# A change to a kernel

A Trainium2 kernel in raw Bass. Each change is traced through the code before it is run; then its result is given, and at the end why.

## The inputs

From the reference program:

~~~python
D_MODEL = 1024
BATCH = 1
SEQ = 128
DEPTH = 1
DEC_BATCH = 1
DEC_SEQ = 512
PAST_LEN = 128
GRID_W = 64
MLSTM_WIDTH = 1024
MLSTM_HEADS = 4
MLSTM_HEAD_DIM = MLSTM_WIDTH // MLSTM_HEADS
MLSTM_CHUNK = 64
S5_WIDTH = 512
S5_GROUP = 16
S5_GROUPS = S5_WIDTH // S5_GROUP
S5_STATE = 64
N_EXPERTS = 16
EXPERT_FF = 1536
CAPACITY_FACTOR = 2
N_DIRS = 2
N_MOD = 6
EPS = 1e-6
IN_SPLITS = [MLSTM_WIDTH, 2 * MLSTM_WIDTH, 3 * MLSTM_WIDTH, 4 * MLSTM_WIDTH,
             4 * MLSTM_WIDTH + 4 * MLSTM_HEADS,
             4 * MLSTM_WIDTH + 4 * MLSTM_HEADS + S5_WIDTH,
             4 * MLSTM_WIDTH + 4 * MLSTM_HEADS + S5_WIDTH + D_MODEL]
IN_COLS = 4 * MLSTM_WIDTH + 4 * MLSTM_HEADS + S5_WIDTH + 2 * D_MODEL
kernel_name = "hybrid_mlstm_s5_ec_diffusion_step"
~~~

The reference program's inputs, by name, type and shape:

~~~text
x_prompt: float32 [1, 128, 1024]
x_sample: float32 [1, 512, 1024]
state_mlstm_C: float32 [1, 1, 2, 4, 256, 256]
state_mlstm_n: float32 [1, 1, 2, 4, 256]
state_mlstm_m: float32 [1, 1, 2, 4]
state_s5_re: float32 [1, 1, 2, 32, 64]
state_s5_im: float32 [1, 1, 2, 32, 64]
c: float32 [1, 1024]
c_ctx: float32 [1024]
w_ada: float32 [1, 1024, 6144]
b_ada: float32 [1, 6144]
norm_mix: float32 [1, 1024]
norm_ffn: float32 [1, 1024]
w_in: float32 [1, 1024, 6672]
b_gate: float32 [1, 4, 4]
head_norm: float32 [1, 4, 256]
s5_a_re: float32 [1, 2, 32, 64]
s5_a_im: float32 [1, 2, 32, 64]
s5_log_dt: float32 [1, 2, 32]
s5_b_re: float32 [1, 32, 64, 16]
s5_b_im: float32 [1, 32, 64, 16]
s5_c_re: float32 [1, 2, 32, 16, 64]
s5_c_im: float32 [1, 2, 32, 16, 64]
s5_d: float32 [1, 512]
w_glu: float32 [1, 512, 512]
b_glu: float32 [1, 512]
w_pA: float32 [1, 1024, 1024]
w_pB: float32 [1, 512, 1024]
w_out: float32 [1, 1024, 1024]
w_router: float32 [1, 1024, 16]
b_router: float32 [1, 16]
w_e1: float32 [1, 16, 1024, 1536]
w_e3: float32 [1, 16, 1024, 1536]
w_e2: float32 [1, 16, 1536, 1024]
norm_final: float32 [1024]
~~~

## The kernel

This version passes the check below. Parts that the changes do not touch are left out, as marked.

~~~python
from contextlib import ExitStack
import numpy as np
import concourse.bass as bass
from concourse import mybir
F32 = mybir.dt.float32
F32R = mybir.dt.float32r
U32 = mybir.dt.uint32
I32 = mybir.dt.int32
ALU = mybir.AluOpType
ACT = mybir.ActivationFunctionType
AX = mybir.AxisListType
P = 128
D = 1024
KD = D // P
LAT, CTX = 512, 128
TOK = LAT + CTX
TH = TOK // 2
NT = TOK // P
H, DH = 4, 256
MW = H * DH
# ... lines 21 to 30 left out
NRAW = 3
NG, TJ, NJ = 4, 32, 3
# ... lines 33 to 40 left out
NSLOT = 3
# ... lines 42 to 49 left out
        self.eng, self.sem, self.n = eng, sem, 0
# ... lines 51 to 54 left out
def program(nc, ar, out):
    with ExitStack() as ctx:
        def sb(name, shape, dt=F32, stack=None):
            return (stack or ctx).enter_context(nc.sbuf_tensor(name, shape, dt))
        sems = {}
        def sem(name):
            if name not in sems:
                sems[name] = ctx.enter_context(nc.semaphore(name))
            return sems[name]
# ... lines 64 to 69 left out
        PS = [ctx.enter_context(nc.psum_tensor(f"bank{i}", [P, 512], F32)) for i in range(8)]
        par = sb("par", [P, PC_N])
        consts = sb("consts", [P, 3, P])
        ident, mask_f, mask_b = consts[:, 0, :], consts[:, 1, :], consts[:, 2, :]
# ... lines 74 to 77 left out
        xT = sb("xT", [P, KD, TOK])
        h_high = nc.alloc_sbuf_tensor_at("h_high", [P, KD, TOK], F32R, offset=xT_at)
# ... lines 80 to 85 stand in the diff
        gtab = spent[:, NT * E:NT * E + 2 * NRAW * KD].rearrange("p (w j k) -> p w j k", w=2, j=NRAW)
        hT_at = nc.sbuf_base
# ... lines 88 to 94 left out
        spare = place[:, 2 * NSLOT:3 * NRAW].rearrange("p x n -> p (x n)")
# ... lines 96 to 114 left out
        UNITS = 18
        def chunk_end(c):
            return UNITS * (c // 4) + ((4, 8, 13, 18)[c % 4] if c < 4 * H else (4, 6)[c - 4 * H])
# ... lines 118 to 121 left out
        def chunk_of(memory, c):
            if c < 4 * H:
                x, n, at = memory[:, 2 * (c % 4 // 2):2 * (c % 4 // 2) + 2], 512, 256 * (c % 2)
            else:
                x, n, at = memory[:, 0:2], 384, 256 * (c % 2)
            return x.rearrange("p x n -> p (x n)")[:, 0:KD * n].rearrange("p (k n) -> p k n", k=KD)[:, :, at:min(at + 256, n)]
# ... lines 128 to 151 left out
        landed, before, per_slot, last_in = [], [], [0] * (NSLOT + 1), [None] * (NSLOT + 1)
# ... lines 153 to 194 left out
        def act_ada(act, c, bank):
            act.wait_ge(sem("ada_done"), c + 1)
            act.activation(adar[:, c % 2, :], PS[bank][:, :], ACT.Copy).then_inc(sem("ada_row"), 1)
# ... lines 198 to 256 left out
        def act_modulate(act, n, dst, ks=range(KD)):
            for k in ks:
# ... lines 259 to 261 left out
                act.activation(dst[:, k, 0:LAT], sq[:, k % 2, 0:LAT], ACT.Identity,
                               scale=gain[:, n, k, 0:1], bias=modT[:, 24 * n + k, 0:1])
                act.activation(dst[:, k, LAT:TOK], sq[:, k % 2, LAT:TOK], ACT.Identity,
                               scale=gain[:, n, k, 1:2],
                               bias=modT[:, 24 * n + k, 1:2]).then_inc(sem("modulated"), 1)
# ... lines 267 to 287 left out
        with ExitStack() as st:
# ... lines 289 to 319 left out
            def _(act):
# ... lines 321 to 326 left out
                a(act.activation(t5[:, 0, :], s5p[:, 2, :], ACT.Exp))
                act.wait_ge(sem("s5_step"), 1)
                a(act.activation(t5[:, 3, :], t5[:, 1, :], ACT.Exp))
                act.activation(rho[:], t5[:, 1, :], ACT.Exp, scale=float(L)).then_inc(sem("s5_curve"), 1)
                act.wait_ge(sem("s5_step"), 2)
                a(act.activation(t5[:, 4, :], t5[:, 2, :], ACT.Sin))
                act.activation(t5[:, 5, :], t5[:, 2, :], ACT.Sin, scale=0.5).then_inc(sem("s5_curve"), 1)
# ... lines 334 to 355 left out
            def _(dve):
# ... lines 357 to 407 left out
                dve.tensor_reduce(sel4[:], ident.rearrange("p (g x) -> p x g", g=4)[:, 0:16, :], AX.X,
# ... lines 409 to 441 left out
        CB = W[:, 0, 0:2048].rearrange("p (r g x) -> p r g x", r=2, g=QG)
# ... lines 443 to 448 stand in the diff
            sp.wait_ge(sem(f"u_out{m % 2}"), 16 * (m // 2 + 1))
# ... lines 450 to 486 left out
        with ExitStack() as st:
# ... lines 488 to 533 left out
            def _(act):
                a = chain(act, "act")
                act.wait_ge(sem("gate_abs"), 1)
                a(act.activation(gt, gt, ACT.Exp, scale=-1.0))
                act.activation(gt, gt, ACT.Ln, bias=1.0).then_inc(sem("gate_ln"), 1)
                def out_u(m):
# ... lines 540 to 543 left out
                    act.activation(dst[:, 0:JL, :], PS[2 + m % 2][:, :].rearrange("p (j i) -> p j i", i=L), ACT.Copy)
                    act.activation(dst[:, JL:J, :], PS[4 + m % 2][:, 0:CTX].rearrange("p (j i) -> p j i", i=L),
                                   ACT.Copy).then_inc(sem("u_copied"), 1)
# ... lines 547 to 594 left out
        with ExitStack() as st:
# ... lines 596 to 598 left out
            CAo = spare[:, 4096:6144].rearrange("p (r g x) -> p r g x", r=2, g=QG)
# ... lines 600 to 602 left out
            T = sb("T", [P, QG, P], F32, st)
# ... lines 604 to 731 left out
            def _(act):
# ... lines 733 to 736 left out
                def turned_coefficients(q, r):
                    for b in range(2):
                        act.wait_ge(sem("cb_turned"), 4 * q + 2 * r + b + 1)
                        act.activation(CT[:, r, 4 * b:4 * b + 4, :].rearrange("p g j -> p (g j)"),
                                       PS[2 + b][:], ACT.Copy).then_inc(sem("ct_copied"), 1)
                def additions(q, r):
                    if q and r == 0:
                        act.wait_ge(sem("xp_copied"), q)
                    for b in range(2):
# ... lines 746 to 748 left out
                        act.activation(V[F, r, gg, 1:JL + 1], src[F, :, 0:JL], ACT.Copy)
                        act.activation(V[F, r, gg, JL + 2:NS_], src[F, :, JL:J], ACT.Copy)
                        act.activation(V[B, r, gg, 1:JL + 1], src[B, :, 0:JL][:, :, ::-1], ACT.Copy)
                        act.activation(V[B, r, gg, JL + 2:NS_], src[B, :, JL:J][:, :, ::-1],
                                       ACT.Copy).then_inc(sem("v_copied"), 1)
# ... lines 754 to 756 left out
                for d in range(2):
                    act.activation(R[:, 2 + d, 0:LAT], negM[:, d, 0:LAT], ACT.Exp, bias=gpar[:, 4 + d:5 + d])
                    ins = act.activation(R[:, 4 + d, :], cum[:, d, :], ACT.Exp, scale=-1.0)
# ... lines 760 to 762 left out
                for q in range(NQ):
# ... lines 764 to 766 left out
                    for x in range(4):
                        act.activation(Kt[:, x:QG:4, :],
                                       PS[6][32 * x:32 * x + GC, 0:2 * (2 * L - 1) * GC].rearrange("p (s n) -> p s n", s=2),
                                       ACT.Copy).then_inc(sem("lags_copied"), 1)
# ... lines 771 to 775 left out
                    for r in range(2):
                        dst = CAo[:, r].rearrange("p g (i c) -> p g i c", c=GC)
                        act.activation(dst[F], CA[F, r, :, 1:L + 1, :], ACT.Copy)
                        ins = act.activation(dst[B], CA[B, r, :, 0:L, :], ACT.Copy)
# ... lines 780 to 789 left out
                    for b in range(2):
                        act.wait_ge(sem("s5_y_done"), 2 * q + b + 1)
                        c0 = (QG * q + 4 * b) * GC
                        act.activation(zC[:, :, c0:c0 + 4 * GC].rearrange("p i (g c) -> p g i c", c=GC),
                                       PS[b][0:J, :].rearrange("p (g i c) -> p g i c", g=4, i=L),
                                       ACT.Copy).then_inc(sem("z_copied"), 1)
# ... lines 796 to 799 left out
            def _(dve):
# ... lines 801 to 803 left out
                for q in range(NQ):
# ... lines 805 to 833 left out
                    v(dve.tensor_tensor(kd[:], bc(s5d[:, g].unsqueeze(2), [GC, QG, GC]),
                                        bc(ident[0:GC, 0:GC].unsqueeze(1), [GC, QG, GC]), ALU.mult))
# ... lines 836 to 882 left out
        haT = spare[:, 0:KD * TOK].rearrange("p (k t) -> p k t", k=KD)
        with ExitStack() as st:
            qk = sb("qk", [P, 2, 4, TOK], F32, st)
            vt = sb("vt", [P, 2, NT, DH + 1], F32, st)
            og = sb("og", [P, 2, NT, DH], F32, st)
            PW = LAT * 5 // 2 + CTX
            Pm = sb("Pm", [P, 2, PW], F32, st)
            negMd = sq
            Qs = rsb[:, 0:2 * (DH + 1)].rearrange("p (b n) -> p b n", b=2)
            nd = sb("nd", [P, 2, DH + 1], F32, st)
            rr = sb("rr", [P, 2], F32, st)
            hacc = sb("hacc", [P, NT, DH], F32, st)
            junk = sb("junk", [P, DH], F32, st)
# ... lines 896 to 904 stand in the diff
            wgl = qk[:, 1].rearrange("p m t -> p (m t)")[:, 0:4 * SW].rearrange("p (k n) -> p k n", k=4)
# ... lines 906 to 912 stand in the diff
                sp.dma_start(wgl.rearrange("p k n -> p (k n)"), ar["w_glu"]).then_inc(sem("wglu_in"), 16)
                sp.dma_start(wr[:].rearrange("p k e -> p (k e)"), ar["w_router"]).then_inc(sem("wr_in"), 16)
                load_weights(sp, CH_H + 2)
                for h in range(H):
# ... lines 917 to 919 left out
                    for d in range(2):
                        sp.dma_start(C0[:, 2 * d:2 * d + 2, :], Cn[h, d]).then_inc(sem("c0_in"), 16)
                    load_weights(sp, CH_H + 2 * h + 4)
                load_weights(sp, CH_M + NSLOT)
# ... lines 924 to 938 stand in the diff
            @block.tensor
            def _(pe):
                def bank_free(u):
                    if u >= 3:
                        pe.wait_ge(sem("proj_copied"), u - 2)
                def turn_z(b):
                    if b >= 4:
                        pe.wait_ge(sem("z_in"), b - 3)
                    for i in range(4):
                        mm = pe.transpose(PS[4 + b % 4][:, i * J:(i + 1) * J],
                                          zC[:, 4 * (b % 2) + i, (b // 2) * P:(b // 2 + 1) * P], ident[0:J, 0:J])
# ... lines 950 to 976 left out
                def project_tokens(c, u):
                    pe.wait_ge(sem("split_low"), KD + c + 1)
                    high, low = chunk_high(c), chunk_low(c)
                    for t in range(NT):
                        bank_free(u)
                        tt = slice(t * P, (t + 1) * P)
                        for k in range(KD):
                            pe.matmul(PS[u % 3][:, 0:DH], h_high[:, k, tt], high[:, k, :], start=(k == 0), stop=False)
                            pe.matmul(PS[u % 3][:, 0:DH], h_high[:, k, tt], low[:, k, :], start=False, stop=False)
                            mm = pe.matmul(PS[u % 3][:, 0:DH], h_low[:, k, tt], high[:, k, :], start=False,
# ... lines 987 to 989 left out
                def proj_qk(h):
                    project_features(4 * h, UNITS * h)
                    project_features(4 * h + 1, UNITS * h + 4)
                def proj_vo(h):
                    project_tokens(4 * h + 2, UNITS * h + 8)
                    project_tokens(4 * h + 3, UNITS * h + 13)
# ... lines 996 to 1002 stand in the diff
                        pe.wait_ge(sem("glu_sig"), 4)
# ... lines 1004 to 1008 left out
                    pe.wait_ge(sem("proj_copied"), UNITS * h + 8)
                    for s in range(NT):
# ... lines 1011 to 1014 left out
                        for k in range(2):
                            if s < 4:
                                mm = pe.matmul(PS[6 + s % 2][:, :], qk[:, b, 2 + k, s * P:(s + 1) * P],
                                               qk[:, b, k, 0:LAT], start=(k == 0), stop=(k == 1))
                            else:
                                mm = pe.matmul(PS[5][:, 2 * P:3 * P], qk[:, b, 2 + k, LAT:TOK],
                                               qk[:, b, k, LAT:TOK], start=(k == 0), stop=(k == 1))
                        mm.then_inc(sem("scores_done"), 1)
                def values(h):
                    b = h % 2
                    pe.wait_ge(sem("p_ready"), NT * (h + 1))
                    pe.wait_ge(sem("proj_copied"), UNITS * h + 13)
                    if h == 0:
                        pe.wait_ge(sem("sel_ready"), 2)
                    pe.wait_ge(sem("c0_in"), 32 * (h + 1))
                    for n in range(10):
# ... lines 1031 to 1033 left out
                        if t < 4:
                            for k in range(2):
                                pe.matmul(PS[6 + d][:, 0:DH + 1], qk[:, b, k, t * P:(t + 1) * P],
# ... lines 1037 to 1040 left out
                        for s in ss:
# ... lines 1042 to 1044 left out
                                o = OFF[d][s] + (t - s if d == 0 else t) * P
                            mm = pe.matmul(PS[3 + d][:, 0:DH + 1], Pm[:, d, o:o + P], vt[:, b, s, :],
# ... lines 1047 to 1057 stand in the diff
                        for f in range(2):
                            for t in range(n):
# ... lines 1060 to 1072 stand in the diff
                    glu(m)
                pe.wait_ge(sem("split_low"), KD)
                proj_qk(0)
                proj_vo(0)
                for h in range(H):
# ... lines 1078 to 1080 left out
                    else:
                        project_features(4 * H, UNITS * H)
# ... lines 1083 to 1085 left out
                    else:
                        project_features(4 * H + 1, UNITS * H + 4)
                    turn(h)
            @block.scalar
            def _(act):
                a = chain(act, "act")
                def glu_sigmoid(m):
# ... lines 1093 to 1096 left out
                    act.activation(sg[:, m % 2, 0:LAT], PS[4 + m % 2][:, :], ACT.Sigmoid, bias=b)
                    act.activation(sg[:, m % 2, LAT:TOK], PS[6 + m % 2][:, 0:CTX], ACT.Sigmoid,
                                   bias=b).then_inc(sem("glu_sig"), 1)
                def round_weights(c):
                    if c < NCH:
                        have_weights(act, chunk_piece(c))
                        if c >= 2:
# ... lines 1104 to 1109 stand in the diff
                        act.wait_ge(sem("units_done"), u + 1)
                        act.activation(qk[:, h % 2, m, t], PS[u % 3][:, 0:TH], ACT.Copy,
                                       scale=DH ** -0.5 if m < 2 else 1.0).then_inc(sem("proj_copied"), 1)
                        if j % 4 == 0:
                            round_weights(4 * h + j // 4 + 1)
                def out_vo(h):
                    for j in range(2 * NT):
                        u = UNITS * h + 8 + j
                        act.wait_ge(sem("units_done"), u + 1)
                        if j < NT:
                            act.activation(vt[:, h % 2, j, 0:DH], PS[u % 3][:, 0:DH],
                                           ACT.Copy).then_inc(sem("proj_copied"), 1)
                        else:
                            act.activation(og[:, h % 2, j - NT, :], PS[u % 3][:, 0:DH],
                                           ACT.Sigmoid).then_inc(sem("proj_copied"), 1)
# ... lines 1125 to 1130 stand in the diff
                        act.activation(qk[:, 0, j // 2, j % 2 * TH:(j % 2 + 1) * TH], PS[u % 3][:, 0:TH],
                                       ACT.Sigmoid).then_inc(sem("proj_copied"), 1)
                        if j == 0:
                            round_weights(NCH - 1)
                def decays(h):
                    act.wait_ge(sem("negmd_ready"), h + 1)
                    for s in range(NT):
                        for d in range(2):
                            col = colT[:, s, d, h:h + 1]
# ... lines 1140 to 1146 stand in the diff
                            ins = act.activation(Pm[:, d, dg:dg + P], negMd[:, d, s * P:(s + 1) * P], ACT.Exp, bias=col)
                            if d == 0 and s < 3:
                                ins = act.activation(Pm[:, d, o + P:o + (4 - s) * P], PS[3][:, (s + 1) * P:LAT],
                                                     ACT.Exp, bias=col)
                            if d == 1 and s > 0:
                                ins = act.activation(Pm[:, d, o:o + s * P], PS[4][:, 0:s * P], ACT.Exp, bias=col)
                        ins.then_inc(sem("decay_ready"), 1)
                def inter(h):
                    for n in range(8):
# ... lines 1156 to 1159 left out
                        act.activation(Qs[:, d, :], PS[6 + d][:, 0:DH + 1], ACT.Copy,
                                       scale=colT[:, t, 2 + d, h:h + 1]).then_inc(sem("inter_ready"), 1)
# ... lines 1162 to 1164 left out
                def finish(h):
                    for r, bank in enumerate((5, 3, 4)):
                        act.wait_ge(sem("h_turned"), 3 * h + r + 1)
                        w = 256 if r < 2 else P
                        for f in range(2):
# ... lines 1170 to 1180 stand in the diff
                    act.activation(h_high[:, k, :], hT[:, k, :], ACT.Copy).then_inc(sem("split_high"), 1)
                round_weights(0)
# ... lines 1183 to 1203 left out
            def _(dve):
# ... lines 1205 to 1209 left out
                def weigh(h):
                    dve.wait_ge(sem("m_spread"), h + 1)
                    for d, mask in enumerate((mask_f, mask_b)):
                        dve.tensor_tensor(negMd[:, d, 0:LAT].rearrange("p (s t) -> p s t", s=4),
                                          PS[3 + d][:, :].rearrange("p (s t) -> p s t", s=4),
                                          bc(mask.unsqueeze(1), [P, 4, P]), ALU.add)
                        ins = dve.tensor_tensor(negMd[:, d, LAT:TOK], PS[5][:, d * P:(d + 1) * P], mask, ALU.add)
# ... lines 1217 to 1229 left out
                def combine(h):
                    for n in range(10):
                        t, d = n // 2, n % 2
                        dve.wait_ge(sem("pv_done"), 10 * h + n + 1)
                        if t < 4:
                            dve.wait_ge(sem("inter_ready"), 8 * h + n + 1)
                            dve.tensor_tensor(nd[:, d, :], PS[3 + d][:, 0:DH + 1], Qs[:, d, :],
                                              ALU.add).then_inc(sem("nd_ready"), 1)
                        else:
                            dve.tensor_copy(nd[:, d, :], PS[3 + d][:, 0:DH + 1]).then_inc(sem("nd_ready"), 1)
# ... lines 1240 to 1242 left out
                        v(dve.scalar_tensor_tensor(rr[:], nd[:, :, DH], -1.0, nd[:, :, DH], ALU.mult, ALU.max))
# ... lines 1244 to 1246 left out
                        v(dve.tensor_scalar(x, nd[:, 0, 0:DH], rr[:, 0:1], None, ALU.mult))
                        v(dve.scalar_tensor_tensor(x, nd[:, 1, 0:DH], rr[:, 1:2], x, ALU.mult, ALU.add))
                        dve.wait_ge(sem("proj_copied"), UNITS * h + 13 + t + 1)
                        v(dve.tensor_tensor(x, x, og[:, h % 2, t, :], ALU.mult))
                        v(dve.scalar_tensor_tensor(junk[:], x, 1.0, x, ALU.mult, ALU.mult, accum_out=ssq[:, t:t + 1]))
                def finish(h):
                    v(dve.tensor_scalar(ssq[:], ssq[:], 1.0 / DH, EPS, ALU.mult, ALU.add))
# ... lines 1254 to 1256 left out
                        ins = dve.tensor_scalar(hacc[:, t, :], hacc[:, t, :], rs5[:, t:t + 1], None, ALU.mult)
                    ins.then_inc(sem("hn_ready"), 1)
# ... lines 1259 to 1268 stand in the diff
                    dve.tensor_copy(dst, PS[4 + b % 4][:, 0:4 * J].rearrange("p (i j) -> p i j", i=4)
                                    ).then_inc(sem("z_in"), 1)
# ... lines 1271 to 1280 left out
                dve.memset(vt[:, :, :, DH:DH + 1], 1.0).then_inc(sem("sel_ready"), 1)
# ... lines 1282 to 1296 left out
                dve.tensor_copy(negM_parts[64:64 + H], rest).then_inc(sem("sel_ready"), 1)
# ... lines 1298 to 1313 left out
        ring_tail = []
        def ring(n):
# ... lines 1316 to 1318 left out
            return ring_tail[0][:, s - len(SLOTS), :]
# ... lines 1320 to 1323 left out
        def load_piece(sp, n):
            name, e, c = moe_pieces[n]
            sp.dma_start(ring(n), ar["w_e" + name[1]][e, c]).then_inc(sem(f"part_in{n % NR}"), 16)
        with ExitStack() as st:
# ... lines 1328 to 1353 left out
            def _(sp):
# ... lines 1355 to 1369 left out
                for n in range(3):
                    load_piece(sp, n)
                sp.wait_ge(sem("parts_ready"), ends["O0"])
                load_piece(sp, 3)
                sp.wait_ge(sem("parts_ready"), ends["O1"])
                load_piece(sp, 4)
            @block.tensor
            def _(pe):
# ... lines 1378 to 1429 left out
                for n, (rows, width, at) in enumerate(((hT[:, 5, :], E, 0), (hT[:, 6, :], 1, NT * E))):
                    pe.wait_ge(sem("presum" if n == 0 else "squares"), 4 if n == 0 else 2 * KD + 1)
                    for t in range(NT):
                        pe.matmul(PS[5][:, at + width * t:at + width * t + width], rows[:, t * P:(t + 1) * P],
                                  pick[:, 0:width], start=True, stop=True)
            @block.scalar
            def _(act):
                for n, (kind, m, k) in enumerate(steps):
# ... lines 1438 to 1443 left out
                    act.activation(a_h[:, n % RING, :], a_raw, ACT.Copy)
                    act.activation(w_h[:, n % RING, 0:width], w_raw, ACT.Copy).then_inc(sem("high_ready"), 1)
# ... lines 1446 to 1456 left out
                act.activation(hT[:, 6, 0:LAT], PS[2][:, :], ACT.Copy)
                act.activation(hT[:, 6, LAT:TOK], PS[3][:, 0:CTX], ACT.Copy).then_inc(sem("squares"), 1)
            @block.gpsimd
            def _(pool):
# ... lines 1461 to 1463 left out
                for w, table in ((0, gain[:, 1]), (1, modT[:, 24:32, :])):
                    for g in range(NG):
                        for b in range(4):
                            to, at = slice(TJ * g, TJ * g + TJ), slice(TJ * b, TJ * b + TJ)
                            for s, j in ((0, slice(0, 2)), (1, slice(2, 3))):
                                v(pool.tensor_copy(gtab[to, w, j, b:KD:4],
                                                   bc(table[at, 2 * g:2 * g + 2, s].unsqueeze(1), [TJ, j.stop - j.start, 2])))
# ... lines 1471 to 1479 left out
            def _(dve):
# ... lines 1481 to 1510 left out
                for n in range(len(steps)):
# ... lines 1512 to 1516 left out
                    if n == 2:
                        dve.wait_ge(sem("shift_done"), 1)
                        for s in range(2):
                            ins = dve.tensor_scalar(cdiag[:, s, :], ident[0:E, 0:E], PS[7][0:E, s:s + 1], float(D),
# ... lines 1521 to 1548 left out
        gvr = sb("gvr", [P, NJ, E], F32, moe)
        gidx = sb("gidx", [CAP, E], I32, moe)
        gidxc = sb("gidxc", [CAPC, 1], I32, moe)
        gidx4 = sb("gidx4", [P, NJ, E], I32, moe)
        ring_tail.append(sb("ring_tail", [P, NR - len(SLOTS), PIECE], F32, moe))
# ... lines 1554 to 1567 left out
        topv = sb("topv", [E, NJ, NG, TJ], F32, moe)
        topf = sb("topf", [E, NJ, NG, TJ], F32, moe)
        gcol = sb("gcol", [P, 1], F32, moe)
        rows = hT[:].rearrange("p k t -> p (k t)")
        xe = sb("xe", [P, 2, NJ, D // NG], F32, moe)
        ys = rows[0:CAP, 2 * D:4 * D].rearrange("p (b d) -> p b d", b=2)
        x = rows[:, 0:2 * NJ * KD * TJ].rearrange("p (b j k c) -> p b j k c", b=2, j=NJ, k=KD)
        h2q = ar["h2"].rearrange("t (q d) -> (t q) d", q=NG)
        sl = sq[:].rearrange("p a b -> p (a b)")[:, 0:NJ * FC].rearrange("p (j f) -> p j f", j=NJ)
        hid = xflat[:, 1536:1536 + NJ * FC].rearrange("p (j f) -> p j f", j=NJ)
        hidT = xflat[:, 2688:2688 + 2 * NJ * FC].rearrange("p (b j f) -> p b j f", b=2, j=NJ)
# ... lines 1579 to 1584 left out
        def x2_row(t):
            return xrow[:, t, :] if t < 2 else ring_tail[0][:, 4, (t - 2) * D:(t - 1) * D]
        def scaled_row(t):
# ... lines 1588 to 1594 stand in the diff
                if t:
                    sp.wait_ge(sem("pool_step"), 3 + t)
# ... lines 1597 to 1612 stand in the diff
            v(pool.memset(topf[:], 0.0))
            for g in range(NG):
# ... lines 1615 to 1617 left out
            for t in range(1, NT):
                pool.wait_ge(sem("row_taken"), RAW_AT[t])
# ... lines 1620 to 1622 left out
        def route_tensor(pe):
            def turn_x2(t):
                if t >= 2:
                    pe.wait_ge(sem("row_taken"), RAW_AT[t - 2])
                for k in range(KD):
# ... lines 1628 to 1633 stand in the diff
            for t in range(NT):
# ... lines 1635 to 1642 stand in the diff
                    for b in range(2):
                        o = 256 * s + P * b
# ... lines 1645 to 1650 stand in the diff
                mm = pe.transpose(PS[5][:, E * j:E * j + E], topf[:, j].rearrange("e g t -> e (g t)"), ident[0:E, 0:E])
            mm.then_inc(sem("route_turned"), 1)
            for j in range(NJ):
                pe.matmul(PS[4][TJ * j:TJ * j + TJ, 0:E], topf[:, j, 0, :], ident[0:E, 0:E], start=True, stop=True)
            pe.wait_ge(sem("route_step"), 6)
            for j in range(NJ):
# ... lines 1657 to 1662 stand in the diff
                if t == 0:
                    for x in range(2):
                        ins = act.activation(scaled_row(t)[:, x * 512:(x + 1) * 512], PS[X2_BANK[t] + x][:, :], ACT.Copy,
                                             scale=rsc[:, t:t + 1])
                    ins.then_inc(sem("row_taken"), 1)
# ... lines 1668 to 1673 stand in the diff
            act.activation(rs[:, 0:1], meanw[:, 0:1], ACT.Exp)
            act.wait_ge(sem("route_step"), 2)
# ... lines 1676 to 1681 stand in the diff
            act.wait_ge(sem("pool_step"), 3)
            spread_g = lambda ap: bc(ap.unsqueeze(1), [E, NG, CAPC])
# ... lines 1684 to 1692 stand in the diff
            dve.reciprocal(rsc[:], rsc[:]).then_inc(sem("route_step"), 1)
            v(dve.memset(PS[4][64:96, P:2 * P], -1.0))
# ... lines 1695 to 1733 left out
            dve.tensor_scalar(gidx4[:].rearrange("p j e -> p (j e)"), PS[5][:, 0:NJ * E], 4.0, gcol[:, 0:1], ALU.mult,
                              ALU.add).then_inc(sem("gidx_ready"), 1)
            dve.wait_ge(sem("route_turned"), 4)
            dve.tensor_copy(gvr[:].rearrange("p j e -> p (j e)"), PS[4][:, E:(NJ + 1) * E])
            dve.tensor_copy(gidxc[:], PS[4][CAPL:CAP, E - 1:E])
            dve.tensor_copy(gidx[:], PS[4][0:CAP, 0:E]).then_inc(sem("gidx_ready"), 1)
        def experts_sync(sp):
            for n in range(AHEAD_MOE, len(moe_pieces)):
                sp.wait_ge(sem("piece_used"), n - NR + 1)
                load_piece(sp, n)
        def experts_gpsimd(pool):
            def gather(e):
                if e >= 2:
                    pool.wait_ge(sem("x_turned"), e - 1)
                for j in range(NJ):
# ... lines 1749 to 1778 left out
        def experts_tensor(pe):
            def have_piece(n):
                pe.wait_ge(sem(f"part_in{n % NR}"), parts_before(n % NR) + 16 * (n // NR + 1))
            def up(name, e, bank):
                for c in range(4):
# ... lines 1784 to 1786 left out
                    for k in range(2):
                        for j in range(NJ):
# ... lines 1789 to 1795 left out
            def down(e):
# ... lines 1797 to 1800 left out
                for js in ((0,), (1,), (2,)) if last else (range(NJ),):
# ... lines 1802 to 1814 left out
                        if not last:
                            mm.then_inc(sem("piece_used"), 1)
# ... lines 1817 to 1822 stand in the diff
                    pe.wait_ge(sem("silu_ready"), e)
                up("w1", e, 0)
# ... lines 1825 to 1830 left out
        def experts_scalar(act):
            for e in range(E):
# ... lines 1833 to 1835 left out
                for j in range(NJ):
# ... lines 1837 to 1839 left out
        def experts_vector(dve):
            v = chain(dve, "dve")
            def take_y(e):
                if e >= 2:
                    dve.wait_ge(sem(f"y_out{e % 2}"), 16 * (e // 2))
                for j in range(NJ):
# ... lines 1846 to 1860 left out
                    if j == NJ - 1 or (e + 1 == E and j == 1):
                        ins.then_inc(sem("y_ready"), 1)
            def turn_x(e):
                dve.wait_ge(sem(f"xe_in{e % 2}"), 16 * NJ * (e // 2 + 1))
# ... lines 1865 to 1868 left out
                gw_, sh_ = (bc(gtab[:, w].rearrange("p j k -> p (j k)").unsqueeze(2), [P, NJ * KD, TJ]) for w in range(2))
# ... lines 1870 to 1874 left out
            for e in range(E):
# ... lines 1876 to 1881 left out
                for j in range(NJ):
# ... lines 1883 to 1892 left out
        def end_sync(sp):
# ... lines 1894 to 1900 left out
                sp.dma_start(mt[:, t, :], ar["moe"][t * P:(t + 1) * P, :]).then_inc(sem(f"part_in{t}"), 16)
            for t in range(NT):
# ... lines 1903 to 1910 stand in the diff
                act.activation(rs[:, t:t + 1], ss[:, t:t + 1], ACT.Sqrt).then_inc(sem("rms_row"), 1)
            act.wait_ge(sem("y_out0"), 16 * E // 2)
# ... lines 1913 to 1977 left out
def kernel(**inputs):
# ... lines 1979 to 1981 left out
    col = lambda a, n: np.asarray(a).reshape(n, P).T
    both = lambda a: np.concatenate([a, a], 0)
# ... lines 1984 to 1986 left out
    arrays["par"] = np.concatenate([
        _feature_major(c2).reshape(P, 16), col(i["b_ada"][0], 48), col(i["norm_mix"][0], 8), col(i["norm_ffn"][0], 8),
        col(i["norm_final"], 8), col(i["head_norm"][0].reshape(-1), 8), col(i["b_glu"][0], 4),
# ... lines 1990 to 1994 left out
    at = _feature_major(_positions())
    arrays["pos"] = np.concatenate([at[:, 0:4, ::GRID_W].reshape(P, -1), at[:, 4:8, 0:GRID_W].reshape(P, -1)], 1)
# ... lines 1997 to 2005 left out
    arrays["Cn"] = np.concatenate([i["state_mlstm_C"][0, 0], i["state_mlstm_n"][0, 0][..., None]], -1)
# ... lines 2007 to 2011 left out
    arrays["w_qk"] = np.stack([_rows_of(side(C_Q, C_K, DH, h)) for h in range(H)])
    arrays["w_vo"] = np.stack([_rows_of(side(C_V, C_O, DH, h)) for h in range(H)])
# ... lines 2014 to 2027 left out
    ar = {k: nc.dram_tensor(k + "_dram", a.shape, mybir.dt.from_np(a.dtype), kind="ExternalInput").ap()
          for k, a in arrays.items()}
# ... lines 2030 to 2034 left out
    shapes = {"y": (TOK, D), "Cn": (2, H, DH, DH + 1), "m": (2, H), "s5": (2, P, GN)}
# ... lines 2036 to 2039 left out
    Cn = np.asarray(r["out_Cn"])
    s5 = np.asarray(r["out_s5"]).reshape(2, 2, SP_, GN).transpose(0, 1, 3, 2)
    full = lambda a: np.ascontiguousarray(a)[None, None]
    return (np.ascontiguousarray(y[LAT:])[None], np.ascontiguousarray(y[:LAT])[None], full(Cn[..., :DH]),
            full(Cn[..., DH]), full(np.asarray(r["out_m"])), full(s5[0]), full(s5[1]))
~~~

## The check

Each version is built for the chip and then run in the instruction-level simulator with its race detector on. The run must end, and the outputs must be finite and agree with the reference within bounds. A version can fail by a data race, a semaphore race, a deadlock, NaN or inf, wrong values, a read of memory that it has not written, or a refusal by the build. The simulator fills memory that was never written with NaN and refuses most reads of bytes that still belong to an earlier tile.

## Change 1, to the kernel above

~~~diff
--- before.py
+++ after.py
@@ -80,6 +80,7 @@
         rsb = sb("rsb", [P, TOK])
         sq = sb("sq", [P, 2, TOK])
         gpar = sb("gpar", [H, 6])
+        wk = sb("wk", [P, H, 2])
         wr = sb("wr", [P, KD, E])
         spent = wr[:].rearrange("p k e -> p (k e)")
         cst = spent[:, 0:NT * E].rearrange("p (t e) -> p t e", t=NT)
@@ -443,6 +444,7 @@
         CT = W[:, 0, 2048:4096].rearrange("p (r g x) -> p r g x", r=2, g=QG)
         t8 = hbT[:].rearrange("p a b -> p (a b)")[:, 0:2 * QG * (L + 1) * GC].rearrange("p (x g m) -> p x g m", x=2, g=QG)
         ud = ar["u"].rearrange("(m g c) (i j) -> m i c g j", m=4, c=GC, i=L)
+        kept = ar["u"].rearrange("(p h) t -> p h t", h=H)
         def turn_u(sp, m):
             sp.wait_ge(sem("u_copied"), m + 1)
             sp.dma_start(ar["u"][m * P:(m + 1) * P, :], sq[:, m % 2, :]).then_inc(sem(f"u_out{m % 2}"), 16)
@@ -896,9 +898,6 @@
             ssq = sb("ssq", [P, NT], F32, st)
             rs5 = sb("rs5", [P, NT], F32, st)
             C0 = sb("C0", [P, 4, DH + 1], F32, st)
-            wk = sb("wk", [P, 2], F32, st)
-            kw = spare[:, KD * TOK:KD * TOK + 2 * DH].rearrange("p (d n) -> p d n", d=2)
-            Co = sb("Co", [P, 4, DH + 1], F32, st)
             sel_at = 2 * NSLOT * 2048 + KD * TOK + 2 * DH
             selH = place_r[:].rearrange("p x n -> p (x n)")[0:96, sel_at:sel_at + H * P].rearrange("p (h n) -> p h n", h=H)
             zT = Pm[:].rearrange("p d n -> p (d n)")[:, 0:4 * TOK].rearrange("p (m t) -> p m t", m=4)
@@ -906,7 +905,6 @@
             sg = vt[:, 1].rearrange("p t n -> p (t n)")[:, 0:2 * TOK].rearrange("p (b t) -> p b t", b=2)
             block = st.enter_context(nc.Block())
             Cn = ar["Cn"].rearrange("d h (k p) n -> h d p k n", p=P)
-            Cout = out["Cn"].rearrange("d h (k p) n -> h d p k n", p=P)
             OFF = {0: [0, 512, 896, 1152], 1: [0, 128, 384, 768]}
             @block.sync
             def _(sp):
@@ -924,15 +922,16 @@
                 sp.wait_ge(sem("proj_copied"), UNITS * H + 2 * (NU - NU_S5))
                 sp.dma_start(ar["gates"][NU - 1], qk[:, 0, NU - 1 - NU_S5, :]
                              ).then_inc(sem("gate_last"), 16)
-                sp.wait_ge(sem("co_ready"), 4 * H)
-                for d in range(2):
-                    sp.dma_start(Cout[H - 1, d], Co[:, 2 * d:2 * d + 2, :]).then_inc(sem("c_last"), 16)
             @block.gpsimd
             def _(pool):
-                for h in range(H - 1):
-                    pool.wait_ge(sem("co_ready"), 4 * (h + 1))
-                    for d in range(2):
-                        pool.dma_start(Cout[h, d], Co[:, 2 * d:2 * d + 2, :]).then_inc(sem("c_out"), 16)
+                pool.wait_ge(sem("sel_ready"), 1)
+                for h in range(H):
+                    if h:
+                        pool.wait_ge(sem("kept_out"), 32 * h)
+                    pool.wait_ge(sem("proj_copied"), UNITS * h + 13)
+                    pool.dma_start(kept[:, h, 0:DH].rearrange("p (k t) -> p k t", k=2),
+                                   qk[:, h % 2, 2:4, LAT:TOK]).then_inc(sem("kept_out"), 16)
+                    pool.dma_start(kept[:, h, DH:2 * DH + 1], vt[:, h % 2, 4, :]).then_inc(sem("kept_out"), 16)
                 for u in range(NU_S5, NU - 1):
                     pool.wait_ge(sem("proj_copied"), UNITS * H + 2 * (u - NU_S5) + 2)
                     pool.dma_start(ar["gates"][u], qk[:, 0, u - NU_S5, :]).then_inc(sem(f"gate_out{u % 2}"), 16)
@@ -996,7 +995,6 @@
                 def scores(h):
                     b = h % 2
                     if h:
-                        pe.wait_ge(sem("co_ready"), 4 * h)
                         pe.wait_ge(sem("ha_ready"), 3 * h)
                     else:
                         pe.wait_ge(sem("sel_ready"), 1)
@@ -1047,11 +1045,6 @@
                                            start=(s == ss[0]), stop=(s == ss[-1]))
                         mm.then_inc(sem("pv_done"), 1)
                 def turn(h):
-                    b = h % 2
-                    pe.wait_ge(sem("proj_copied"), UNITS * (h + 1) + (16 if h + 1 < H else 4))
-                    for k in range(2):
-                        mm = pe.transpose(PS[0][:, k * P:(k + 1) * P], qk[:, b, 2 + k, LAT:TOK], ident)
-                    mm.then_inc(sem("k_turned"), 1)
                     pe.wait_ge(sem("hn_ready"), h + 1)
                     for r, bank in enumerate((5, 3, 4)):
                         n = 2 if r < 2 else 1
@@ -1060,13 +1053,6 @@
                                 o = (f * n + t) * P
                                 mm = pe.transpose(PS[bank][:, o:o + P], hacc[:, 2 * r + t, f * P:(f + 1) * P], ident)
                         mm.then_inc(sem("h_turned"), 1)
-                    pe.wait_ge(sem("kw_ready"), h + 1)
-                    for n in range(4):
-                        d, k = n // 2, n % 2
-                        if n >= 2:
-                            pe.wait_ge(sem("co_ready"), 4 * h + n - 1)
-                        pe.matmul(PS[6 + k][:, 0:DH + 1], kw[:, d, k * P:(k + 1) * P], vt[:, b, 4, :], start=True,
-                                  stop=True).then_inc(sem("c_done"), 1)
                 for b in range(8):
                     turn_z(b)
                 for m in range(4):
@@ -1104,6 +1090,8 @@
                             act.wait_ge(sem("units_done"), chunk_end(c - 2))
                         act.activation(chunk_high(c), chunk_raw(c), ACT.Copy).then_inc(sem("split_high"), 1)
                 def out_qk(h):
+                    if h >= 2:
+                        act.wait_ge(sem("kept_out"), 32 * (h - 1))
                     for j in range(8):
                         m, t = j // 2, slice(j % 2 * TH, (j % 2 + 1) * TH)
                         u = UNITS * h + j
@@ -1125,6 +1113,7 @@
                         if j % NT == 0:
                             round_weights(4 * h + j // NT + 3)
                 def out_gate(first, last):
+                    act.wait_ge(sem("kept_out"), 32 * (H - 1))
                     for j in range(first, last):
                         u = UNITS * H + j
                         act.wait_ge(sem("units_done"), u + 1)
@@ -1140,7 +1129,7 @@
                             if s == 4:
                                 act.activation(Pm[:, d, PW - CTX:PW], negMd[:, d, LAT:TOK], ACT.Exp, bias=col)
                                 at = TOK - 1 if d == 0 else LAT
-                                ins = act.activation(wk[:, d:d + 1], negMd[:, d, at:at + 1], ACT.Exp, bias=col)
+                                ins = act.activation(wk[:, h, d:d + 1], negMd[:, d, at:at + 1], ACT.Exp, bias=col)
                                 continue
                             o = OFF[d][s]
                             dg = o if d == 0 else o + s * P
@@ -1170,11 +1159,6 @@
                             ins = act.activation(haT[:, 2 * h + f, r * 256:r * 256 + w], PS[bank][:, f * w:(f + 1) * w],
                                                  ACT.Copy, scale=par[:, PC_HN + 2 * h + f:PC_HN + 2 * h + f + 1])
                         ins.then_inc(sem("ha_ready"), 1)
-                    if h:
-                        act.wait_ge(sem("c_out"), 32 * h)
-                    for n in range(4):
-                        act.wait_ge(sem("c_done"), 4 * h + n + 1)
-                        act.activation(Co[:, n, :], PS[6 + n % 2][:, 0:DH + 1], ACT.Copy).then_inc(sem("co_ready"), 1)
                 act.wait_ge(sem("gate_out0"), 16 * 7)
                 act.wait_ge(sem("gate_out1"), 16 * 6)
                 for k in range(KD):
@@ -1259,10 +1243,6 @@
                     if h + 1 < H:
                         split_weights(4 * h + 7)
                         split_weights(4 * h + 8)
-                    dve.wait_ge(sem("k_turned"), h + 1)
-                    for d in range(2):
-                        ins = dve.tensor_scalar(kw[:, d, :], PS[0][:, 0:2 * P], wk[:, d:d + 1], None, ALU.mult)
-                    ins.then_inc(sem("kw_ready"), 1)
                 for b in range(8):
                     dve.wait_ge(sem("z_turned"), b + 1)
                     dst = zT[:, b // 2, :].rearrange("p (j i) -> p i j", i=L)[:, 4 * (b % 2):4 * (b % 2) + 4, :]
@@ -1588,7 +1568,19 @@
             return rows[:, t * D:(t + 1) * D]
         X2_BANK = (2, 6, 2, 6, 2)
         RAW_AT = (2, 3, 4, 5, 6)
+        kv = ring_tail[0][:, 3, 0:H * (2 * DH + 1)].rearrange("p (h n) -> p h n", h=H)
+        kw = [ring_tail[0][:, 3, 2052:2564], ring_tail[0][:, 2, 2056:2568]]
+        Co = ring_tail[0][:, 2, 0:2056].rearrange("p (b n f) -> p b n f", b=2, n=4)
+        Cout = out["Cn"].rearrange("d h (k p) n -> h d p k n", p=P)
         def route_sync(sp):
+            def store_memory(h):
+                sp.wait_ge(sem("co_ready"), 4 * h + 4)
+                if h:
+                    sp.wait_ge(sem("c_out"), 32 * h)
+                for d in range(2):
+                    sp.dma_start(Cout[h, d], Co[:, h % 2, 2 * d:2 * d + 2, :]).then_inc(sem("c_out"), 16)
+            sp.wait_ge(sem("kept_out"), 32 * H)
+            sp.dma_start(kv, kept[:, :, 0:2 * DH + 1]).then_inc(sem("kv_in"), 16)
             for n in (5, 6):
                 load_piece(sp, n)
             for t in range(NT):
@@ -1597,16 +1589,21 @@
                 else:
                     sp.wait_ge(sem("row_taken"), 1)
                 sp.dma_start(ar["h2"][t * P:(t + 1) * P, :], scaled_row(t)).then_inc(sem("h2_out"), 16)
-            load_piece(sp, 7)
             sp.wait_ge(sem("x2_turned"), NT)
             sp.dma_start(nfin, ar["nfin"]).then_inc(sem("nfin_in"), 16)
-            sp.wait_ge(sem("xe_in0"), 16 * NJ)
-            load_piece(sp, 8)
             sp.wait_ge(sem("row_taken"), RAW_AT[-1])
             for t in range(NT):
                 sp.dma_start(ar["moe"][t * P:(t + 1) * P, :], x2_row(t)).then_inc(sem("xrow_out"), 16)
+            for h in range(2):
+                store_memory(h)
+            sp.wait_ge(sem("xe_in0"), 16 * NJ)
             sp.wait_ge(sem("xrow_out"), 16 * NT)
             load_piece(sp, 9)
+            for h in range(2, H):
+                store_memory(h)
+            sp.wait_ge(sem("c_out"), 32 * H)
+            for n in (7, 8):
+                load_piece(sp, n)
         def route_gpsimd(pool):
             v = chain(pool, "pool")
             pool.memset(topv[:], 0.0)
@@ -1628,6 +1625,21 @@
                     mm = pe.transpose(PS[X2_BANK[t] + k // 4][:, (k % 4) * P:(k % 4 + 1) * P],
                                       xT[:, k, t * P:(t + 1) * P], ident)
                 mm.then_inc(sem("x2_turned"), 1)
+            def turn_keys(h):
+                if h:
+                    pe.wait_ge(sem("kw_ready"), h)
+                else:
+                    pe.wait_ge(sem("kv_in"), 16)
+                for k in range(2):
+                    mm = pe.transpose(PS[3][:, k * P:(k + 1) * P], kv[:, h, k * P:(k + 1) * P], ident)
+                mm.then_inc(sem("k_turned"), 1)
+            def memory(h):
+                pe.wait_ge(sem("kw_ready"), h + 1)
+                for n in range(4):
+                    if 4 * h + n >= 2:
+                        pe.wait_ge(sem("co_ready"), 4 * h + n - 1)
+                    pe.matmul(PS[7 * (n % 2)][:, 0:DH + 1], kw[h % 2][:, n * P:(n + 1) * P], kv[:, h, DH:2 * DH + 1],
+                              start=True, stop=True).then_inc(sem("c_done"), 1)
             turn_x2(0)
             turn_x2(1)
             pe.wait_ge(sem("route_step"), 3)
@@ -1635,8 +1647,12 @@
                 o = TJ * (t // 2)
                 mm = pe.matmul(PS[4][o:o + TJ, (t % 2) * P:(t % 2 + 1) * P], lgp[:, t, :], ident, start=True, stop=True)
             mm.then_inc(sem("route_turned"), 1)
-            for t in range(2, NT):
-                turn_x2(t)
+            turn_x2(2)
+            turn_keys(0)
+            turn_x2(3)
+            turn_keys(1)
+            turn_x2(4)
+            memory(0)
             pe.wait_ge(sem("lg_exp"), 3)
             for g in range(NG):
                 for s in range(2):
@@ -1645,6 +1661,7 @@
                         mm = pe.matmul(PS[1][TJ * g:TJ * g + TJ, o:o + P], spread[:, 2 * g + b, s, :], ident,
                                        start=True, stop=True)
             mm.then_inc(sem("route_turned"), 1)
+            memory(1)
             pe.wait_ge(sem("route_step"), 5)
             pe.wait_ge(sem("lg_exp"), 5)
             for j in range(NJ):
@@ -1657,6 +1674,10 @@
                 mm = pe.transpose(PS[4][:, E + E * j:2 * E + E * j], topv[:, j].rearrange("e g t -> e (g t)"),
                                   ident[0:E, 0:E])
             mm.then_inc(sem("route_turned"), 1)
+            turn_keys(2)
+            turn_keys(3)
+            memory(2)
+            memory(3)
         def route_scalar(act):
             def take_x2(t):
                 act.wait_ge(sem("x2_turned"), t + 1)
@@ -1668,6 +1689,20 @@
                 for x in range(2):
                     ins = act.activation(x2_row(t)[:, x * 512:(x + 1) * 512], PS[X2_BANK[t] + x][:, :], ACT.Copy)
                 ins.then_inc(sem("row_taken"), 1)
+            def weigh_keys(h):
+                act.wait_ge(sem("k_turned"), h + 1)
+                if h >= 2:
+                    act.wait_ge(sem("c_done"), 4 * h - 4)
+                for d in range(2):
+                    ins = act.activation(kw[h % 2][:, d * DH:(d + 1) * DH], PS[3][:, 0:DH], ACT.Copy, scale=wk[:, h, d:d + 1])
+                ins.then_inc(sem("kw_ready"), 1)
+            def take_memory(h):
+                if h >= 2:
+                    act.wait_ge(sem("c_out"), 32 * (h - 1))
+                for n in range(4):
+                    act.wait_ge(sem("c_done"), 4 * h + n + 1)
+                    act.activation(Co[:, h % 2, n, :], PS[7 * (n % 2)][:, 0:DH + 1], ACT.Copy
+                                   ).then_inc(sem("co_ready"), 1)
             act.wait_ge(sem("route_step"), 1)
             act.activation(rsc[:], rsc[:], ACT.Sqrt).then_inc(sem("lg_exp"), 1)
             act.wait_ge(sem("lg_exp"), 1)
@@ -1676,6 +1711,8 @@
             act.activation(lg[:], lg[:], ACT.Exp).then_inc(sem("lg_exp"), 1)
             for t in range(NT):
                 take_x2(t)
+                if t in (2, 3):
+                    weigh_keys(t - 2)
             act.activation(spread[:], bc(modT[:, 40:48, :].unsqueeze(3), [P, KD, 2, TJ]), ACT.Copy
                            ).then_inc(sem("lg_exp"), 1)
             act.wait_ge(sem("route_step"), 4)
@@ -1684,9 +1721,15 @@
             act.activation(topv[:, 2, :, 0:CAPC], spread_g(partv[64:64 + E, 0:CAPC]), ACT.Copy).then_inc(sem("lg_exp"), 1)
             act.activation(topf[:, 2, :, 0:CAPC], spread_g(parti[64:64 + E, 0:CAPC]), ACT.Copy,
                            bias=float(LAT)).then_inc(sem("lg_exp"), 1)
+            take_memory(0)
             act.wait_ge(sem("route_turned"), 2)
             act.activation(gate2.rearrange("p s d -> p (s d)"), PS[1][:, :], ACT.Copy
                            ).then_inc(sem("lg_exp"), 1)
+            take_memory(1)
+            weigh_keys(2)
+            weigh_keys(3)
+            take_memory(2)
+            take_memory(3)
         def route_vector(dve):
             v = chain(dve, "dve")
             v(dve.tensor_scalar(rsc[:], PS[5][:, NT * E:NT * E + NT], EPS, None, ALU.add))
@@ -1817,6 +1860,7 @@
                     if last:
                         mm.then_inc(sem("piece_used"), 1)
             pe.wait_ge(sem("lg_exp"), 6)
+            pe.wait_ge(sem("co_ready"), 4 * H)
             for e in range(E):
                 pe.wait_ge(sem("x_turned"), e + 1)
                 if e:
@@ -1903,8 +1947,6 @@
                 sp.wait_ge(sem("y_done"), t + 1)
                 sp.dma_start(out["y"][t * P:(t + 1) * P, :], mt[:, t, :]).then_inc(sem("out_done"), 16)
             sp.wait_ge(sem("out_done"), 16 * NT)
-            sp.wait_ge(sem("c_out"), 32 * (H - 1))
-            sp.wait_ge(sem("c_last"), 32)
         def end_scalar(act):
             def root(t):
                 act.wait_ge(sem("ms_inverse"), t + 1)
~~~

### Trace

1. Hunks in diff order.
 - `wk` becomes `[P, H, 2]` at program level, 32 bytes per partition.
 - `kept` is a DRAM view of `ar["u"]`, `(p h) t`.
 - The mLSTM block loses `wk`, `kw`, `Co`, `Cout` and the sync `c_last` stores.
 - gpsimd now stores keys and values per head to `kept` (`kept_out`).
 - `scores` loses its `co_ready` wait. `turn` loses the key transposes (PS[0], `k_turned`) and the four memory matmuls (PS[6], PS[7], `kw_ready`, `c_done`).
 - `out_qk` and `out_gate` gain `kept_out` waits. `decays` writes `wk[:, h, d:d+1]`. scalar `finish` loses its `Co` copies, and vector `finish` its `kw` products.
 - The route phase adds `kv`, `kw`, `Co` in `ring_tail` slots 2 and 3, `store_memory`, the `kv` load, and later loads of pieces 7 and 8.
 - The route tensor code adds `turn_keys` (PS[3]) and `memory` (PS[0], PS[7]); the scalar code adds `weigh_keys` and `take_memory`.
 - The experts wait for `co_ready` 16; the end drops the old waits.

2. Shapes. `ar["u"]` is 512 rows by 640, so `kept` is [128, 4, 640]. A head uses 0:256 and 256:513, inside 640. `kv` takes 4*513 = 2052 elements, `kw[0]` 2052:2564, `Co` 2*4*257 = 2056, `kw[1]` 2056:2568. `x2_row` reaches element 3072 of slot 4 in the same ring, so a slot holds these ranges.

3. Are the right bytes kept? Keys are `qk[:, h % 2, 2:4, LAT:TOK]`, two 128-column blocks; `turn_keys` transposes each, as the removed code did. Values are `vt[:, h % 2, 4, :]`, 257 columns. The ones column comes from the memset that raises `sel_ready`, and the pool waits for 1. `proj_copied` at `UNITS * h + 13` covers eight qk units and vt copies 0 to 4. Contents agree.

4. Does head h+2 overwrite a buffer still being stored? `out_qk(2)` waits for `kept_out` 32, `out_qk(3)` for 64, `out_gate` for 96. The pool waits for 32*h before issuing head h, so 32 means that both stores of head 0 have landed and no later one is counted. These waits close it.

5. `scores(h)` without `co_ready`: PS[6] and PS[7] were last read by `inter(h-1)`. `combine` waits for `inter_ready`, `hn_ready` follows, `turn` waits for that, and `ha_ready` 3*h comes after. The removed wait is covered.

6. Head 3's stores: the last explicit wait inside the block is 96; the only explicit wait for 128 is in `route_sync`. `qk` and `vt` are released at the end of the block. What the next block puts there first is in left-out lines, and what the end of this block waits for is not traced here, so this place stays open.

7. Route banks. `X2_BANK = (2, 6, 2, 6, 2)`, and `turn_x2` writes `PS[X2_BANK[t] + k // 4]` for k = 0..7. So t = 0, 2, 4 use banks 2 and 3, and t = 1, 3 use banks 6 and 7. Columns are `(k % 4) * P`, 0 to 512, the whole of each bank. The reader is `take_x2(t)` on the scalar engine: it waits for `x2_turned` t+1 and copies `PS[X2_BANK[t] + x][:, :]` for x = 0, 1.

8. PE order is now `turn_x2(2)`, `turn_keys(0)`, `turn_x2(3)`, `turn_keys(1)`, `turn_x2(4)`, `memory(0)`. Is bank 3 free when `turn_keys(0)` writes it? `turn_x2(2)` waits for `row_taken` 2, meaning t = 0 has been taken, then fills banks 2 and 3 and raises `x2_turned` to 3. `turn_keys(0)` has one wait, `pe.wait_ge(sem("kv_in"), 16)`, and then writes `PS[3][:, 0:256]`.

9. Could `kv_in` bring the missing order? The load that raises it is the first in `route_sync`, behind `kept_out` 128 alone; nothing there depends on t = 2 having been copied. The taking of t = 2 is signalled by `row_taken` 4 (`RAW_AT[2]`), and PE waits for that value only in `turn_x2(4)`, two calls later. So the scalar read of bank 3 for t = 2 and the PE transposes of keys 0 into the same columns have no order in either direction. If PE is ahead, x2 columns 512:768 of tokens 256 to 383 are replaced by keys. If they overlap, the Trainium skill's page on PSUM says that a TensorE write and a ScalarE read of one bank and quadrant at once is a collision.

10. The next trip: `turn_keys(1)` waits for `kw_ready` 1, raised by `weigh_keys(0)` after `take_x2(2)`, so that write to bank 3 is ordered. `turn_x2(4)` then waits for `row_taken` 4, which is met before `weigh_keys(0)`; it overwrites all of bank 3 without waiting for `kw_ready` 2. The `weigh_keys(1)` read of keys 1 in `PS[3][:, 0:DH]` is unordered with it. A second unordered pair.

11. `memory(0)` waits for `kw_ready` 1 and, from n = 2, for `co_ready`. Its n = 1 matmul writes `PS[7]`, 0:257. Bank 7 holds x2 of t = 3, which `take_x2(3)` reads. On the scalar queue that read follows `weigh_keys(0)`, so `kw_ready` 1 precedes it. The intervening `row_taken` 4 also stands for t = 2 alone. A third unordered pair.

12. Is there a hang before that? `memory(0)` needs `co_ready` 1 and 2 from `take_memory(0)`, which waits for `route_step` 4 and `pool_step` 3, behind vector lines left out. The first `route_turned` is raised before `memory(0)`. `take_memory(2)` needs `c_out` 32 and `take_memory(3)` 64; `store_memory(0)` and `store_memory(1)` are issued before the sync wait on `xe_in0`. `turn_keys(2)` comes after the last `route_turned`. No cycle shows.

13. Ring slots: pieces 7 and 8 now load after `c_out` 128, which follows every `co_ready`, hence every matmul reading `kv` and `kw`. `Co` half h%2 is reused only after `c_out` 32*(h-1). The slots are ordered. New operands are fp32 PE and ScalarE accesses and ScalarE reads from PSUM, all legal by the PSUM page's access table.

14. Forecast: the decisive fault is bank 3. `turn_keys(0)` writes it with only `kv_in` awaited while the scalar engine still owes its copy of x2 row tile 2. No schedule adds an order, so the race detector should report it, with the pairs of steps 10 and 11 behind it. Wrong values would be the visible effect if the race went unreported. Step 6 is left open.

Verdict before the run: it fails with a data race (chance of passing: 4 in 100).

### Result

The version failed with a data race.

~~~text
PsumBankConflict: PSUM bank conflict (core 0): Activation READ(bank3) and the earlier PE WRITE(bank3) both use PSUM bank 3, partitions 0-31, and nothing orders them: the earlier instruction is PE instruction #4048 and engine Activation is only synchronized with PE instructions through #4046.
Prior Instruction I-8594 :  PE Matmult out=[dt.float32@bank3_set+128:[[512, 128], [1, 128]]] in=[dt.float32@consts_set:[[384, 128], [1, 128]], dt.float32@ring_tail_set+9344:[[15360, 128], [1, 128]]] start_tensor_calc=True stop_tensor_calc=True is_transpose=True tile_size=(128, 128) tile_position=(0, 0)  update:S[k_turned]++1
Current Instruction I-14357 : ACT Activation out=[dt.float32@ring_tail_set+12800:[[15360, 128], [1, 512]]] in=[dt.float32@bank3_set:[[512, 128], [1, 512]], 0, 1, 0] func=ActivationFunctionType.Copy  update:S[row_taken]++1
~~~

## Trying a fix

Step 9 found this fault: the Activation read of bank3 into ring_tail_set+12800 is the x = 1 copy of `take_x2(2)`, and PE #4048 is the k = 1 transpose of `turn_keys(0)`, from ring_tail_set+9344. The patch also orders the pairs of steps 10 and 11.

~~~diff
--- before.py
+++ after.py
@@ -1631,4 +1631,5 @@
                 else:
                     pe.wait_ge(sem("kv_in"), 16)
+                    pe.wait_ge(sem("row_taken"), RAW_AT[2])
                 for k in range(2):
                     mm = pe.transpose(PS[3][:, k * P:(k + 1) * P], kv[:, h, k * P:(k + 1) * P], ident)
@@ -1652,4 +1653,5 @@
             turn_x2(3)
             turn_keys(1)
+            pe.wait_ge(sem("kw_ready"), 2)
             turn_x2(4)
             memory(0)
~~~

`row_taken` 4 puts the copy of t = 2 before `turn_keys(0)`. `kw_ready` 2 puts the read of keys 1 before `turn_x2(4)`, and, since `take_x2(3)` precedes it on the scalar queue, also frees bank 7 for `memory(0)`. Neither wait needs later PE work, so no cycle appears. Bank 3 is free for `turn_keys(2)` through `co_ready`. What remains is a fault further on in the route phase, resting on left-out lines; it is the smaller likelihood. Chance of passing: 84 in 100.

The patched version passed the check.

The run confirms that the two waits together end the bank 3 race without a hang; the patched version was not run on a chip. The patch cures the fault and keeps the whole change. It gives up the overlap of `turn_keys(0)` with `take_x2(2)`, and holds all of `turn_x2(4)`, bank 2 included, until keys 1 are weighed. The `kw_ready` wait, for steps 10 and 11, was not tested alone.

## Why change 1 failed

The rule, from the message: two engines that use one PSUM bank on the same 32-partition quadrant need an order between them, and program order on PE gives none against the scalar engine. In the old kernel only `turn_x2` calls, each behind `row_taken`, reused these x2 banks here, and keys were turned in `PS[0]` in the earlier block.

A chip could be harmed: keys can replace x2 values before the copy. Not run on a chip.

The trace in hindsight. Steps 8 and 9 decided it, and the message names their pair.

One count in step 9 is wrong: `turn_x2(4)` is the third PE call after `turn_keys(0)`, behind `turn_x2(3)` and `turn_keys(1)`, not two calls later. The missing order it describes is right.

The further pairs of steps 10 and 11 follow from the printed code; no run names them.

Step 6 was left open; those head 3 stores are unchanged in the patched version, and the check reports no fault there. The unseen vector lines in step 12 likewise cause no hang in that version.

To carry over. When PE work is slotted between calls that alternate PSUM banks, check for each new write, and for each old write that now follows a new read, which semaphore value says that the bank's last reader on another engine has finished, and whether PE waits before the write, rather than in a later call, for that value or for one that can only come after it.
